# A change to a kernel

A Trainium2 kernel in raw Bass. Each change is traced through the code before it is run; then its result is given, and at the end why.

## The inputs

From the reference program:

~~~python
D_MODEL = 1024
BATCH = 1
SEQ = 512
DEPTH = 1
GLA_HEADS = 4
GLA_DK = 128
GLA_DV = 256
GLA_GATE_RANK = 16
GLA_TAU = 16.0
GLA_CHUNK = 64
NSA_HEADS = 8
NSA_GROUPS = 2
NSA_REP = NSA_HEADS // NSA_GROUPS
NSA_DH = 64
NSA_CMP_LEN = 32
NSA_CMP_STRIDE = 16
NSA_SLC_LEN = 64
NSA_N_SEL = 16
NSA_WINDOW = 512
NSA_Q_BLOCK = 128
D_FF = 2816
RMS_EPS = 1e-6
NEG = -1e30
GLA_QK_W = GLA_HEADS * GLA_DK
GLA_V_W = GLA_HEADS * GLA_DV
NSA_Q_W = NSA_HEADS * NSA_DH
NSA_KV_W = NSA_GROUPS * NSA_DH
NSA_GATE_W = NSA_HEADS * 3
IN_SPLITS = (GLA_QK_W, GLA_QK_W, GLA_V_W, GLA_V_W, GLA_GATE_RANK,
             NSA_Q_W, NSA_KV_W, NSA_KV_W, NSA_KV_W, NSA_KV_W, NSA_KV_W, NSA_KV_W,
             NSA_GATE_W, D_MODEL, D_MODEL)
IN_WIDTH = 4 * GLA_QK_W // 2 + 2 * GLA_V_W + GLA_GATE_RANK + NSA_Q_W + 6 * NSA_KV_W + NSA_GATE_W + 2 * D_MODEL
GRID_W = 64
D_MIX = D_MODEL
D_CONV = D_MIX // 2
D_ATTN = D_MIX - D_CONV
HEAD_DIM = 64
N_HEADS = D_ATTN // HEAD_DIM
CONV_WIDTH = 31
def setup_inputs(seed=0):
    out = dict(first_inputs(seed))
    for name, value in second_inputs(seed + 1).items():
        if name != "x":
            out[name + "_2"] = value
    return out
def setup_inputs(seed=0):
    import zlib
    import numpy as np
    out = dict(_drawn_inputs(seed))
    spreads = {}
    factors = {'nsa_cmp_pe_k': 8.0,
     'norm1_g_2': 8.0,
     'q_norm_g_2': 8.0,
     'k_norm_g_2': 8.0,
     'rpb_2': 8.0,
     'dw_bias_2': 20.001,
     'conv_ln_g_2': 29.197,
     'conv_ln_b_2': 31.276,
     'norm2_g_2': 5.865}
    for name, (base, spread) in spreads.items():
        noise = np.random.default_rng([zlib.crc32(name.encode()), seed]).standard_normal(out[name].shape)
        drawn = base * np.exp(spread * noise) if base else spread * noise
        out[name] = jnp.asarray(drawn.astype(out[name].dtype))
    for name, factor in factors.items():
        out[name] = (out[name] * factor).astype(out[name].dtype)
    return out
~~~

## The kernel

This version passes the check below. Parts that the changes do not touch are left out, as marked.

~~~python
import functools
from contextlib import ExitStack
import numpy as np
import concourse.bass as bass
from concourse import mybir
ALU = mybir.AluOpType
ACT = mybir.ActivationFunctionType
F32 = mybir.dt.float32
F32R = mybir.dt.float32r
I32 = mybir.dt.int32
AX = mybir.AxisListType
P = 128
S = 512
# ... lines 14 to 18 left out
EPS = 1e-6
NEG = -1e30
GH, DK, DV, RANK, TAU, CH = 4, 128, 256, 16, 16.0, 64
# ... lines 22 to 36 left out
GV, GQ, GK, MISC = 0, 8, 12, 16
# ... lines 38 to 46 left out
NBANK = 4
class Phase:
    def __init__(self, name, nt, k, c0, t0, b0):
        self.name, self.nt, self.k, self.c0, self.t0, self.b0 = name, nt, k, c0, t0, b0
# ... lines 51 to 87 left out
PV_COLS = [("g_mix_pre", KD), ("g_mix_post", KD), ("g_ffn_pre", KD), ("g_ffn_post", KD),
           ("g_norm1", KD), ("g_norm2", KD), ("b_alpha", GH), ("gla_g", DV // P),
# ... lines 90 to 96 left out
CT_COLS = [("ident", P), ("ones", P), ("sel", KD * NACH), ("reset", S), ("causal64", P), ("bias0", S), ("bias1", S),
# ... lines 98 to 103 left out
def constants():
# ... lines 105 to 110 left out
    put("ones", np.ones((P, P)))
# ... lines 112 to 137 left out
def two_blocks_kernel(nc, A):
    with ExitStack() as ctx:
# ... lines 140 to 142 left out
        def sem(name):
            if name not in sems:
                sems[name] = ctx.enter_context(nc.semaphore(name))
            return sems[name]
# ... lines 147 to 157 left out
        sq = sb("sq", [P, 2, S])
# ... lines 159 to 169 left out
        pj = sb("pj", [P, 35, S], F32, sc1)
# ... lines 171 to 186 left out
        with ExitStack() as gla:
            bT = sb("bT", [P, GH, S], F32, gla)
            qe = sb("qe", [P, S], F32, gla)
            ke = sb("ke", [P, S], F32, gla)
            kd = sb("kd", [P, S], F32, gla)
            kdS = sb("kdS", [P, TT, P], F32, gla)
            vS = sb("vS", [P, TT, DV], F32, gla)
            attnT = sb("attnT", [P, TT, P], F32, gla)
            st = sb("st", [P, NCH - 1, DV], F32, gla)
            dec = sb("dec", [P, NCH], F32, gla)
        with ExitStack() as nsa:
            sb("bT_kept", [P, GH, S], F32, nsa)
# ... lines 199 to 212 left out
        rs4 = [sq[:, 0, :], sq[:, 1, :], ssum[:], spare[:]]
        v_by_token = pj[:, GV:GV + 2 * TT, :].rearrange("p (t a) s -> p t (a s)", t=TT)
        sg = pj[:, 0:KD, :]
        sgn = pj[:, KD:2 * KD, :]
        zT = pj[:, KD:2 * KD, :]
# ... lines 218 to 245 left out
        B = [ctx.enter_context(nc.psum_tensor(f"bank{i}", [P, S], F32)) for i in range(8)]
# ... lines 247 to 255 left out
        ident, ones = cst("ident"), cst("ones")
# ... lines 257 to 279 left out
            if len(WINDOWS[j]) == 1:
                return gview_of(r)[:, 1 + br, i:i + 1, :]
            return gview_of(r)[:, 1 + br, i:last[1] + 1:last[1] - i, :] if last[0] == br else gview_of(r)[:, 1 + br:2 + last[0], i, :]
        def gview_of(r):
            return gates[:].rearrange("p i (g r b) -> p r b i g", g=NG, r=NR)[:, r]
        def upd_bank(c):
# ... lines 286 to 292 stand in the diff
        M_DONE = (1, 2, 4, 5)
        OG_ROOM = KD - sum(M_DRAIN)
        MBANK = (1, 7)
        SBANK, TBANK, OBANK = (2, 3), (0, 4), (5, 6)
        def over_slot(n):
            return keys[:, n - MISC, :]
        KX = {(0, 0, 0): over_slot(KCT), (0, 1, 0): over_slot(VCT), (0, 1, 1): over_slot(VST), (0, 0, 1): over_slot(KST),
              (1, 0, 0): over_slot(VWT), (1, 1, 0): keys_too[:], (1, 1, 1): over_slot(MISC), (1, 0, 1): over_slot(KWT)}
        KSRC = (pj[:, KST, :], pj[:, KWT, :])
# ... lines 302 to 311 left out
        def _(sp):
            def load(c_slot, c_wait, block0):
                if c_wait is not None:
                    sp.wait_ge(sem("w_lo"), c_wait)
                sp.dma_start(raw[:, c_slot, :], A["w"][:, bass.ds(block0 * P, CW)])\
# ... lines 317 to 352 left out
                sp.wait_ge(sem("bank_free"), NBANK + PH["dn2"].t0 + kt + 1)
# ... lines 354 to 356 left out
        def _(pool):
# ... lines 358 to 383 left out
            def head_root(h):
                pool.wait_ge(sem("gla_rs"), GH + h + 1)
                rs, t = rs4[h], nx[:]
                linked(pool.tensor_tensor(t, rs, rs, ALU.mult))
                linked(pool.tensor_tensor(t, t, bT[:, h, :], ALU.mult))
                linked(pool.tensor_scalar(t, t, -0.25, 0.75, ALU.mult, ALU.add))
                linked(pool.tensor_tensor(rs, rs, t, ALU.mult))
            def head_gated(h):
                for e in range(2):
                    o = pj[:, GQ + h if e == 0 else GK + h, :]
                    r_ = pj[:, GRR + 2 * h + e, :]
# ... lines 395 to 398 left out
            for h in range(GH):
                low((m + 2 * h) % 2, m + 2 * h + 1)
                head_gated(h)
                if h < GH - 1:
                    low((m + 2 * h + 1) % 2, m + 2 * h + 2)
                    head_root(h + 1)
            pool.wait_ge(sem("gla_fin"), 2 * GH)
            lows(m + 2 * GH - 1, PH["gu1"].c0 + 2)
# ... lines 407 to 410 left out
            def add_taps(t, n):
                for u in range(t, t + n):
                    pool.wait_ge(sem("conv_mul"), u + 1)
                    pool.wait_ge(sem("conv_add"), u + 1)
                    pool.tensor_tensor(yT[:, 3, :], yT[:, 3, :], tmp[:, u % 2, :], ALU.add)\
# ... lines 416 to 422 left out
        def _(act):
# ... lines 424 to 428 left out
                    act.wait_ge(sem("chunk_done"), used)
# ... lines 430 to 432 left out
                    act.wait_ge(sem("chunk_done"), it * p.nc4 + (p.c0 + j + 1))
# ... lines 434 to 437 left out
                act.wait_ge(sem("chunk_done"), it * p.nc4 + (p.c0 + j + 1))
# ... lines 439 to 442 left out
                act.wait_ge(sem("chunk_done"), it * per + (p.c0 + j + 1))
# ... lines 444 to 450 left out
                                act.wait_ge(sem("chunk_done"), it * p.nc4 + (p.c0 + q + 1))
# ... lines 452 to 472 left out
            def square(n, src, it=0, wait=None):
# ... lines 474 to 477 left out
                act.activation(sq[:, n % 2, :], src(), ACT.Square).then_inc(sem("sq_ready"), 1)
            def rsqrt(n, bank, width, summed, r=nr[:], guess=None):
                act.wait_ge(*summed)
                act.activation(r, bank, ACT.Ln, scale=1.0 / width, bias=vec("eps")).then_inc(sem("ln_ready"), 1)
                act.wait_ge(sem("ln_ready"), n)
                act.activation(r if guess is None else guess, r, ACT.Exp, scale=-0.5).then_inc(sem("nr_ready"), 1)
            def high_of_x(use, gain, ready=None, norm=None, beside=False, kts=range(KD)):
                for kt in kts:
                    if ready is not None:
                        act.wait_ge(sem(ready), kt + 1)
                    act.activation(aH[:, kt, :], xT[:, kt, :], ACT.Copy, scale=vec(gain, kt))\
# ... lines 489 to 500 left out
            def high_of_first(kt):
                act.wait_ge(sem(f"x_landed{kt if kt < 2 else kt // 2 * 2}"), 16)
                act.activation(aH[:, kt, :], xT[:, kt, :], ACT.Copy, scale=vec("g_mix_pre", kt)).then_inc(sem("h1_hi"), 1)
# ... lines 504 to 522 left out
            def group(p, base, tiles=4):
                for q in range(tiles * p.nc4 // 4):
                    ahead(p, base * p.nc4 // 4 + q)
# ... lines 526 to 552 left out
            group(p, 12)
# ... lines 554 to 561 left out
            def log_gate(h):
                act.wait_ge(sem("alpha_z"), h + 1)
                if h >= 2:
                    act.wait_ge(sem("b_ready"), h - 1)
                lnb = tmp[:, h % 2, :]
                act.activation(lnb, B[ALPHA_BANK[h]][:], ACT.Abs, bias=vec("b_alpha", h)).then_inc(sem("la_act"), 1)
                act.wait_ge(sem("la_act"), 3 * h + 1)
                act.activation(lnb, lnb, ACT.Exp, scale=-1.0).then_inc(sem("la_act"), 1)
                act.wait_ge(sem("la_act"), 3 * h + 2)
                act.activation(lnb, lnb, ACT.Ln, bias=1.0).then_inc(sem("la_act"), 1)
            log_gate(0)
            log_gate(1)
            group(p, 16, 2)
            act.wait_ge(sem("kin_ready"), 4)
            act.wait_ge(sem("v_S"), 2)
            high_of_keys(0)
            high_of_keys(1)
            group(p, 18, 2)
# ... lines 580 to 602 stand in the diff
                    act.activation(sq[:, e, :], B[e][:], ACT.Square).then_inc(sem("gla_sq"), 1)
            def queries(r):
# ... lines 605 to 617 stand in the diff
            def root_of_heads():
                act.wait_ge(sem("gla_head"), GH + 1)
                for h in range(GH):
                    act.activation(rs4[h], bT[:, h, :], ACT.Ln).then_inc(sem("gla_rs"), 1)
                for h in range(GH):
                    act.wait_ge(sem("gla_rs"), h + 1)
                    act.activation(rs4[h], rs4[h], ACT.Exp, scale=-0.5).then_inc(sem("gla_rs"), 1)
                act.preload_act_table_set("exp_and_others")
            def tanh_of_r(n):
                act.wait_ge(sem("bank_free"), NBANK + PH["mgn"].t0)
                if n >= 2:
                    act.wait_ge(sem("r_silu"), n - 1)
                act.activation(tmp[:, n % 2, :], pj[:, GRR + n, :], ACT.Tanh, scale=0.5).then_inc(sem("r_tanh"), 1)
            def probabilities(r, j):
                k = r * (PER_R - 1) + j - 1
                done = maxima_before(r, j)
                for g in range(NG):
                    for u, (_, _, cols) in enumerate(windows(j)):
# ... lines 636 to 638 left out
                        act.activation(p, p, ACT.Exp, scale=-1.0, bias=nmx[:, k % 2, u, g:g + 1],
                                       accum_out=rsum[:, k % 2, u, g:g + 1]).then_inc(sem("nsa_exp"), 1)
            def over_sums(r, j):
                k = r * (PER_R - 1) + j - 1
                act.wait_ge(sem("nsa_gsc"), k + 1)
                for g in range(NG):
                    for u, (_, _, cols) in enumerate(windows(j)):
                        p = pS[:, k % 2, g, cols]
                        act.activation(p, p, ACT.Copy, scale=gsc[:, k % 2, u, g:g + 1]).then_inc(sem("nsa_p"), 1)
            def heads_out(r):
                act.wait_ge(sem("nsa_pv"), (r + 1) * PER_R)
                act.activation(pj[:, NQ + r, :], B[OBANK[r % 2]][:], ACT.Copy).then_inc(sem("nsa_out"), 1)
            for s, (r, j) in enumerate(NSTEPS):
                if j == 0:
                    act.wait_ge(sem("cmp_sub"), r + 1)
                    act.activation(scS[:], scS[:], ACT.Exp, scale=2.0 ** -r).then_inc(sem("cmp_exp"), 1)
# ... lines 655 to 672 left out
            act.wait_ge(sem("gla_fin"), 2 * GH)
            act.wait_ge(sem("og_room"), 1)
            for kt in range(KD):
                if kt == OG_ROOM:
                    act.wait_ge(sem("chunk_done"), PH["mgn"].c0 + 2 * KD)
                act.activation(aH[:, kt, :], pj[:, GRR + kt, :], ACT.Copy).then_inc(sem("og_hi"), 1)
# ... lines 679 to 681 left out
                act.wait_ge(sem("bank_free"), NBANK + PH["mgn"].t0 + tiles)
                act.activation(dst, dst, ACT.Sigmoid).then_inc(sem("gates_mix"), 1)
            def gate_and_split():
                gate(sgn, 2 * KD)
                act.wait_ge(sem("nsa_out"), NR)
                for kt in range(KD // 2):
                    act.activation(onH[:, kt, :], pj[:, NQ + kt, :], ACT.Copy).then_inc(sem("on_hi"), 1)
            gemm(PH["pg"], mid=(lambda: gate(sg, KD), gate_and_split))
            def high_mix(it, t):
                act.wait_ge(sem("pn_mix"), it * 4 + (t + 1))
                act.activation(aH[:, bass.ds(it * 4 + t, 1), :], B[(PH["pn"].t0 + t) % NBANK][:].unsqueeze(1), ACT.Copy)\
# ... lines 693 to 706 left out
            def swiglu(p, before, norm, by_k=False):
                def silu(it, j):
                    act.wait_ge(sem("ff_gate"), it * 2 + (before + j + 1))
                    act.activation(sq[:, j, :], sq[:, j, :], ACT.Silu).then_inc(sem("ff_silu"), 1)
                def high_f(it, j):
                    act.wait_ge(sem("ff_f"), it * 2 + (before + j + 1))
                    act.activation(fH[:, bass.ds(it * 2 + j, 1), :], tmp[:, j, :].unsqueeze(1), ACT.Copy)\
# ... lines 714 to 754 left out
                act.wait_ge(sem("bank_free"), NBANK + p.t0 + t + 1)
# ... lines 756 to 759 left out
            def square_of_head(kind, pp):
# ... lines 761 to 764 left out
                act.activation(sq[:, "qk".index(kind), :], pk[:, slot_of(kind, pp), :], ACT.Square).then_inc(sem("qk_sq"), 1)
            def head_roots(pp):
# ... lines 767 to 769 left out
                act.activation(hroot, B[6][:, 0:4 * TT], ACT.Ln, scale=1.0 / DH, bias=vec("eps")).then_inc(sem("qk_ln"), 1)
                act.wait_ge(sem("qk_ln"), pp + 1)
                act.activation(hroot, hroot, ACT.Exp, scale=-0.5).then_inc(sem("qk_exp"), 1)
            def head_roots_wide(pp):
                act.wait_ge(sem("qk_root"), pp + 1)
                for of in range(2):
                    act.activation(hwide[:, of].rearrange("p t (h d) -> p t h d", h=2),
                                   hroot[:, 2 * TT * of:2 * TT * (of + 1)].rearrange("p (t h) -> p t h", h=2).unsqueeze(3)
                                   .to_broadcast([P, TT, 2, DH]),
                                   ACT.Copy, scale=(DH ** -0.5, 1.0)[of]).then_inc(sem("qk_wide"), 1)
            def probabilities(s):
                for hf in range(2):
                    act.wait_ge(sem("na_max"), 2 * s + hf + 1)
                    act.activation(p2[:, s % 3, hf, :], p2[:, s % 3, hf, :], ACT.Exp, scale=-1.0, bias=nm2[:, s, hf:hf + 1],
                                   accum_out=rs2[:, s, hf:hf + 1]).then_inc(sem("na_exp"), 1)
            def over_sums(s):
                act.wait_ge(sem("na_rec"), s + 1)
                for hf in range(2):
                    act.activation(p2[:, s % 3, hf, :], p2[:, s % 3, hf, :], ACT.Copy, scale=rs2[:, s, hf:hf + 1])\
# ... lines 789 to 795 left out
            def taps(u0, n):
                for u in range(u0, u0 + n):
                    act.wait_ge(sem("conv_add"), u)
                    act.activation(tmp[:, u % 2, :], up[:, 3, u:u + S], ACT.Copy, scale=pv[:, w + u:w + u + 1])\
# ... lines 800 to 810 left out
            for t in range(1, NT2):
# ... lines 812 to 835 left out
                if t == 4:
                    act.wait_ge(sem("conv_in"), 2)
                    act.activation(yT[:, 3, :], up[:, 3, 0:S], ACT.Identity, scale=pv[:, w:w + 1], bias=vec("dw_bias", 3))\
# ... lines 839 to 855 left out
            def tanh_of_conv(j):
                act.wait_ge(sem("conv_x"), j + 1)
                act.activation(sq[:, j % 2, :], yT[:, j, :], ACT.Tanh, scale=0.5).then_inc(sem("conv_tanh"), 1)
            def high_of_conv(j):
                act.wait_ge(sem("conv_silu"), j + 1)
                act.activation(aH[:, j, :], yT[:, j, :], ACT.Copy, scale=0.5).then_inc(sem("conv_hi"), 1)
# ... lines 862 to 890 left out
            def square_and_high(t):
                square(n5 + 4 + t, lambda: xT[:, t, :], wait=(sem("bank_free"), NBANK + q.t0 + t + 1))
                if t == 4:
                    act.wait_ge(sem("out2_conv"), 1)
                act.activation(aH[:, (t + 4) % KD, :], xT[:, t, :], ACT.Copy, scale=vec("g_norm2", t)).then_inc(sem("h4_hi"), 1)
# ... lines 896 to 909 left out
        def _(pe):
# ... lines 911 to 915 left out
                        pe.wait_ge(sem("bank_free"), it * 4 + (p.t0 + base + t + 1))
# ... lines 917 to 933 left out
                            mm.then_inc(sem("chunk_done"), 1)
# ... lines 935 to 950 left out
                        pe.wait_ge(sem("bank_free"), it * per + (NBANK + p.t0 + t - ago))
# ... lines 952 to 957 left out
                        mm.then_inc(sem("chunk_done"), 1)
                return mm
            def token_sums(out, src, start, stop):
                for t in range(TT):
                    mm = pe.matmul(out[:, t:t + 1], src[:, t * P:(t + 1) * P], ones[:, 0:1], start=start and t == 0, stop=stop,
                                   skip_group_check=True)
                return mm
            def total_with_last(used, bank):
# ... lines 966 to 968 left out
                token_sums(bank, sq[:, (used - 1) % 2, :], False, True).then_inc(sem("sum_ready"), 1)
            def idle_products(n):
                for _ in range(n):
                    pe.matmul(B[7][:], ones, ct[:, 0:S], start=True, stop=True, skip_group_check=True)
# ... lines 973 to 977 left out
            def total(used, bank):
                pe.wait_ge(sem("sq_used"), used)
                pe.matmul(bank[:], ones, ssum[:], start=True, stop=True).then_inc(sem("sum_ready"), 1)
# ... lines 981 to 985 left out
            def group(g, tiles=4, **kw):
                tile_products(p, 0, 4 * g, tiles, aH, aL, **kw)
            pe.wait_ge(sem("bank_free"), NBANK)
# ... lines 989 to 1008 left out
                    mm.then_inc(sem("chunk_done"), 1)
# ... lines 1010 to 1014 left out
                    pe.wait_ge(sem("bank_free"), NBANK + 1)
                tile_products(p, 0, t, 1, aH, aL, alone=B[in1_bank(t)], idle=True)
            group(2)
            pe.wait_ge(sem("ct_landed"), 48)
            pe.wait_ge(sem("bank_free"), NBANK + p.t0 + 8)
            for tile, bank, name in ((VST, B[4], "v_T"), (VWT, B[5], "v_T"), (MISC, B[6], "gate_T")):
                for t in range(TT):
                    mm = pe.transpose(bank[:, t * P:(t + 1) * P], pj[:, tile, t * P:(t + 1) * P], ident)
# ... lines 1023 to 1034 left out
                            pe.wait_ge(sem("bank_free"), p.t0 + 4 * g + t + 1)
# ... lines 1036 to 1040 left out
                        mm.then_inc(sem("chunk_done"), 1)
# ... lines 1042 to 1052 left out
            def log_gate(h):
                pe.matmul(B[ALPHA_BANK[h]][:], wa2[:, h * DK:(h + 1) * DK], pj[0:RANK, MISC, :], start=True, stop=True)\
                    .then_inc(sem("alpha_z"), 1)
            pe.wait_ge(sem("v_S"), 2)
            log_gate(0)
            log_gate(1)
# ... lines 1059 to 1061 left out
            pe.wait_ge(sem("b_ready"), 2)
# ... lines 1063 to 1067 left out
            group(5)
            log_gate(2)
            pe.wait_ge(sem("cmp_out"), 1 + NG)
            log_gate(3)
            group(6, 3)
            def head_of_gla(h, ago):
                at = [0]
                def gate_products():
                    n = R_UNITS[at[0]]
# ... lines 1077 to 1084 stand in the diff
                mm.then_inc(sem("gla_kdT"), 1)
                for t in range(TT):
                    c = slice(t * P, (t + 1) * P)
                    mm = pe.matmul(B[5][:, c], ke[:, c], qe[:, c], start=True, stop=True)
                mm.then_inc(sem("gla_s"), 1)
# ... lines 1090 to 1095 stand in the diff
                    r = slice((c % 2) * CH, (c % 2) * CH + CH)
                    pe.matmul(upd_bank(c), kdS[r, c // 2, :], vS[r, c // 2, :],
                              start=True, stop=True).then_inc(sem("gla_upd"), 1)
                gate_products()
                pe.wait_ge(sem("gla_att"), h + 1)
                pe.wait_ge(sem("gla_st"), h * (NCH - 1) + (NCH - 1))
                for e in range(2):
                    ec = slice(e * P, (e + 1) * P)
                    for t in range(TT):
                        pe.matmul(B[e][:, t * P:(t + 1) * P], vS[:, t, ec], attnT[:, t, :], start=True, stop=(t == 0),
                                  skip_group_check=True)
                        for c in (2 * t, 2 * t + 1):
                            if c:
                                cc = slice(c * CH, (c + 1) * CH)
                                mm = pe.matmul(B[e][:, cc], st[:, c - 1, ec], qe[:, cc], start=False, stop=True,
                                               skip_group_check=True)
# ... lines 1112 to 1118 stand in the diff
            vv = (vsS, vwS)
            rows = [slice(g * DH, (g + 1) * DH) for g in range(NG)]
            done = [0]
            def gate_products(n):
                for u in range(done[0], done[0] + n):
                    mm = beside(PH["mgn"], u // (4 * KD), 4, MBANK, (u % (4 * KD),), 1)
                    if u == 4 * KD * NR - sum(M_DRAIN) - 1:
                        mm.then_inc(sem("og_room"), 1)
                done[0] += n
# ... lines 1128 to 1179 left out
            pe.wait_ge(sem("bank_free"), NBANK + PH["mgn"].t0)
            for s in range(len(NSTEPS) + 2):
                if s == 0:
                    pe.wait_ge(sem("gla_raw"), GH)
                    gate_products(M_UNITS[0] - 1)
                    scores(0, 0, 0)
                    gate_products(1)
                elif s < len(NSTEPS):
                    scores(s, *NSTEPS[s])
                    if s == 1:
                        pe.wait_ge(sem("gla_head"), GH + 1)
                    gate_products((M_LAST if NSTEPS[s][0] == NR - 1 else M_UNITS)[NSTEPS[s][1]])
                elif s == len(NSTEPS):
                    gate_products(M_DRAIN[0])
# ... lines 1194 to 1197 left out
                if s == len(NSTEPS):
                    gate_products(M_DRAIN[1])
# ... lines 1200 to 1216 left out
                        pe.wait_ge(sem("bank_free"), p.t0 + t + 1)
# ... lines 1218 to 1223 left out
                    mm.then_inc(sem("chunk_done"), 1)
            for t in range(4, 8):
                if t == 6:
                    pe.wait_ge(sem("bank_free"), NBANK + p.t0 + 1)
# ... lines 1228 to 1237 left out
            def add_up(k):
                pe.wait_ge(sem("sq_ready"), 4 * KD + k + 1)
                pe.matmul(B[6][:], ones, sq[:, k % 2, :], start=(k == 0), stop=(k == KD - 1),
# ... lines 1241 to 1246 left out
            def head_sums(pp):
# ... lines 1248 to 1250 left out
                for of in range(2):
                    for t in range(TT):
                        c = 2 * (of * TT + t)
                        mm = pe.matmul(B[6][:, c:c + 2], sq[:, of, t * P:(t + 1) * P], cst("sel")[:, 0:2], start=True, stop=True,
# ... lines 1255 to 1271 left out
                    pe.wait_ge(sem("bank_free"), NBANK + PH["in2"].t0 + IN2.index(("v", pp)) + 1)
# ... lines 1273 to 1324 left out
            pe.wait_ge(sem("bank_free"), p.t0 + 1)
# ... lines 1326 to 1341 left out
            pe.wait_ge(sem("bank_free"), p.t0 + 2)
# ... lines 1343 to 1345 left out
            low_products(range(KD - 3, KD)).then_inc(sem("chunk_done"), 1)
# ... lines 1347 to 1350 left out
            mm.then_inc(sem("chunk_done"), 1)
            for t in range(2, NT2):
                if t >= 4:
                    pe.wait_ge(sem("bank_free"), NBANK + p.t0 + max(t - 1, 1))
                pe.wait_ge(sem("w_lo"), p.c0 + t + 1)
                for k in range(KD):
# ... lines 1357 to 1365 left out
                    if k == 4 and t == NT2 - 1:
                        pe.wait_ge(sem("ln_add"), 3)
                        pe.wait_ge(sem("conv_out"), 3)
                        pe.matmul(B[7][:], ones, ssum[:], start=True, stop=True).then_inc(sem("sum_ready"), 1)
# ... lines 1370 to 1378 left out
                mm.then_inc(sem("chunk_done"), 1)
            p = PH["out2"]
            seen = set()
            for n, (t, k) in enumerate(OUT2):
# ... lines 1383 to 1404 left out
                        pe.wait_ge(sem("bank_free"), NBANK + p.t0 - 1)
# ... lines 1406 to 1411 left out
                        pe.wait_ge(sem("bank_free"), NBANK + p.t0)
# ... lines 1413 to 1438 left out
                seen.add(t)
                if n % CB == CB - 1:
                    mm.then_inc(sem("chunk_done"), 1)
# ... lines 1442 to 1448 left out
        def _(dve):
# ... lines 1450 to 1455 left out
            dve.memset(nr[:, 0:1], 0.0).then_inc(sem("bank_free"), NBANK)
            for name, n in (("gla_head", 1), ("conv_add", 2), ("ff_fL", 2)):
                dve.sem_inc(sem(name), n)
            def newton(n, guess=nr):
# ... lines 1460 to 1463 left out
                link(dve.scalar_tensor_tensor(r, t, 1.5, guess[:], ALU.add, ALU.mult))
# ... lines 1465 to 1468 left out
            def add_square(n, it=0):
                dve.wait_ge(sem("sq_ready"), it * 4 + (n + 1))
                dve.wait_ge(sem("sq_used"), it * 4 + n)
                dve.tensor_tensor(ssum[:], ssum[:], sq[:, n % 2, :], ALU.add).then_inc(sem("sq_used"), 1)
            def norm(n, bank, guess=nr):
                dve.wait_ge(sem("ln_ready"), n)
                link(dve.tensor_scalar(nx[:], bank[:], 1.0 / D, EPS, ALU.mult, ALU.add))
                newton(n, guess)
            def token_root(n, bank, width, guess=root):
                dve.wait_ge(sem("ln_ready"), n)
                link(dve.tensor_scalar(root_x, narrow(bank), 1.0 / width, EPS, ALU.mult, ALU.add))
# ... lines 1480 to 1482 left out
                dve.scalar_tensor_tensor(root, root_t, 1.5, guess, ALU.add, ALU.mult).then_inc(sem("root_ready"), 1)
# ... lines 1484 to 1495 left out
                        dve.wait_ge(sem("chunk_done"), it * p.nc4 + (p.c0 + p.last_chunk(t)))
                        write(it, t, B[(p.t0 + t) % NBANK])
            def normed_to(dst):
                def write(it, t, bank):
                    dve.tensor_tensor(dst[:, bass.ds(it * 4 + t, 1), :], bank[:].unsqueeze(1), nr[:].unsqueeze(1), ALU.mult)\
                        .then_inc(sem("bank_free"), 1)
                return write
            def copy_and_square(p, dst, u):
                def write(it, t, bank):
                    dve.wait_ge(sem("sq_ready"), it * 4 + (u * KD + t + 1))
                    dve.tensor_scalar(dst[:, bass.ds(it * 4 + t, 1), :], bank[:].unsqueeze(1), 1.0, None, ALU.mult)\
                        .then_inc(sem("bank_free"), 1)
# ... lines 1508 to 1511 left out
                    dve.tensor_copy(dst[:, t, :], B[(p.t0 + t) % NBANK][:]).then_inc(sem("bank_free"), 1)
# ... lines 1513 to 1519 left out
            def add_first_squares(a, b):
                for n in range(a, b):
                    dve.wait_ge(sem("sq_ready"), n + 1)
                    dve.wait_ge(sem("sq_used"), n)
                    if n:
                        dve.tensor_tensor(ssum[:], ssum[:], B[6 + n % 2][:], ALU.add).then_inc(sem("sq_used"), 1)
# ... lines 1526 to 1538 left out
            def group(g, tiles=4, first=0):
                for t in range(4 * g + first, 4 * g + first + tiles):
                    dve.wait_ge(sem("chunk_done"), p.c0 + t + 1)
                    slot = t + IN1_FIRST if t < IN1_EARLY else t - IN1_EARLY
                    dve.tensor_tensor(pj[:, slot, :], B[(p.t0 + t) % NBANK][:], nr[:], ALU.mult)\
                        .then_inc(sem("bank_free"), 1)
            for t in range(8):
                dve.wait_ge(sem("chunk_done"), max(t + 1, 4))
                dve.tensor_tensor(pj[:, IN1_FIRST + t, :], B[in1_bank(t)][:], nr[:], ALU.mult).then_inc(sem("bank_free"), 1)
            dve.wait_ge(sem("bank_free"), NBANK + p.t0 + 8)
            for i, (tile, pe_name) in enumerate(((KCT, "pe_k"), (VCT, "pe_v"))):
                for a in range(CL // CST):
                    src = pj[:, tile, a * CST:a * CST + NCMP * CST].rearrange("p (n b) -> p b n", b=CST)
                    pos = pv[:, PV_AT[pe_name] + a * CST:PV_AT[pe_name] + (a + 1) * CST].unsqueeze(2)\
                        .to_broadcast([P, CST, NCMP])
                    dve.tensor_tensor(kin[i][:, a * CST:(a + 1) * CST, :], src, pos, ALU.add).then_inc(sem("kin_ready"), 1)
            group(2)
# ... lines 1556 to 1562 left out
                dve.wait_ge(sem("chunk_done"), p.c0 + 4 * g + 4)
                for t in range(TT):
                    dve.tensor_scalar(v_by_token[:, t, (g - 3) * S:(g - 2) * S], B[(p.t0 + 4 * g + t) % NBANK][:], root[:, t:t + 1],
                                      None, ALU.mult).then_inc(sem("bank_free"), 1)
            values_by_token(3)
            dve.wait_ge(sem("ct_landed"), 48)
            def log_gate(h):
                dve.wait_ge(sem("la_act"), 3 * h + 3)
                link(dve.tensor_scalar(bT[:, h, :], B[ALPHA_BANK[h]][:], vec("b_alpha", h), 0.0, ALU.add, ALU.min))
                link(dve.tensor_tensor(bT[:, h, :], bT[:, h, :], tmp[:, h % 2, :], ALU.subtract))
                dve.tensor_tensor_scan(bT[:, h, :], cst("reset"), bT[:, h, :], 0.0, ALU.mult, ALU.add)\
                    .then_inc(sem("b_ready"), 1)
            log_gate(0)
            log_gate(1)
            dve.memset(attnT[:], 0.0).then_inc(sem("attn_zero"), 1)
            values_by_token(4)
            def low_of_keys(br):
                for g in (1, 0):
                    rows, other = group_rows[g], group_rows[1 - g]
                    dve.wait_ge(sem("keys_hi"), 4 * br + 4)
                    if g == 0:
                        dve.wait_ge(sem("keys_lo"), 4 * br + 2)
                    for half in (other, rows):
                        dve.tensor_tensor(KX[br, g, 1][half], KSRC[br][rows], KX[br, g, 0][rows].bitcast(F32), ALU.subtract)\
                            .then_inc(sem("keys_lo"), 1)
                        if g == 0 and half is other:
                            dve.wait_ge(sem("keys_lo"), 4 * br + 3)
            low_of_keys(0)
# ... lines 1591 to 1596 left out
                    .then_inc(sem("cmp_out"), 1)
            dve.wait_ge(sem("cmp_out"), 1)
            for g, rows in enumerate(group_rows):
                for half in (rows, group_rows[1 - g]):
                    dve.tensor_copy(kcx[half, g, 0:NCP], kcT[rows, :]).then_inc(sem("keys_c"), 1)
                dve.wait_ge(sem("keys_c"), 4 * g + 2)
# ... lines 1603 to 1643 stand in the diff
                    if c == 0:
                        dve.tensor_copy(st[:, 0, :], u).then_inc(sem("gla_st"), 1)
                    else:
# ... lines 1647 to 1665 stand in the diff
                    dve.wait_ge(sem("nsa_qhi"), r * NG + g + 1)
                    dve.scalar_tensor_tensor(qst[group_rows[1 - g], r % 2, g, :], pj[rows, NQ + r, :], DH ** -0.5 * 2.0 ** r,
                                             qst[rows, r % 2, g, :].bitcast(F32), ALU.mult, ALU.subtract).then_inc(sem("nsa_qlo"), 1)
            low_of_queries(0)
            dve.wait_ge(sem("gates_ready"), 1)
            gview = gates[:].rearrange("p i (g r b) -> p r b i g", g=NG, r=NR)
            gcmp = gates[:].rearrange("p i (g r b) -> p b i g r", g=NG, r=NR)[:, 0]
            dve.tensor_tensor(gcmp, gcmp, maskc[:, :, :, 0:1].to_broadcast([P, TT, NG, NR]), ALU.mult).then_inc(sem("gates_valid"), 1)
            def compressed(r):
                for g in range(NG):
# ... lines 1676 to 1679 left out
                    dve.tensor_tensor(scS[:, :, g, :], parts[:, 0], biasc[:, :, g, :], ALU.add).then_inc(sem("cmp_half"), 1)
                    dve.wait_ge(sem("cmp_half"), r * NG + g + 1)
                    dve.tensor_tensor(scS[:, :, g, :], parts[:, 1], scS[:, :, g, :], ALU.add).then_inc(sem("nsa_max"), 1)
# ... lines 1683 to 1687 left out
            def compressed_over_sums(r):
                dve.wait_ge(sem("cmp_exp"), r + 1)
                dve.tensor_reduce(csum[:], scS[:], AX.X, ALU.add).then_inc(sem("cmp_dve"), 1)
# ... lines 1691 to 1698 left out
            def masked_max(r, j):
# ... lines 1700 to 1702 left out
                for g in range(NG):
                    dve.wait_ge(sem("nsa_s"), (r * PER_R + j) * NG + g + 1)
                    for u, (_, i, cols) in enumerate(windows(j)):
                        dve.tensor_tensor_reduce(out=pS[:, k % 2, g, cols], in0=B[SBANK[g]][:, cols], in1=biasg[g][:, S - (i + 1) * P:S],
                                                 scale=-2.0 ** -r, scalar=3e38, op0=ALU.add, op1=ALU.min,
# ... lines 1708 to 1725 left out
            def gate_out(r, t):
                if r * 4 + t == KD:
                    dve.wait_ge(sem("gla_fin"), 2 * GH)
                beside(PH["mgn"], r, 4, t, B[MBANK[t % 2]], 0)
            for s, (r, j) in enumerate(NSTEPS):
# ... lines 1731 to 1746 left out
                for n in SILU_AT.get(s, ()):
                    dve.wait_ge(sem("r_tanh"), n + 1)
                    dve.scalar_tensor_tensor(pj[:, GRR + n, :], tmp[:, n % 2, :], 1.0, pj[:, GRR + n, :], ALU.add, ALU.mult)\
                        .then_inc(sem("r_silu"), 1)
            copied(*NSTEPS[-1])
            dve.wait_ge(sem("gla_fin"), 2 * GH)
            low_of("og", lambda kt: pj[:, GRR + kt, :], range(KD))
            gate_out(NR - 1, 3)
            dve.wait_ge(sem("gates_mix"), 1)
            def times_gate(it, t, bank):
                s_ = sg[:, bass.ds(it * 4 + t, 1), :]
                dve.tensor_tensor(s_, bank[:], s_, ALU.mult).then_inc(sem("bank_free"), 1)
            evict(PH["pg"], times_gate, 0, 1)
            for kt in range(KD // 2):
                dve.wait_ge(sem("on_hi"), kt + 1)
                dve.tensor_tensor(onL[:, kt, :], pj[:, NQ + kt, :], onH[:, kt, :].bitcast(F32), ALU.subtract)\
# ... lines 1763 to 1767 left out
            def add_gated(t):
                p = PH["pn"]
                dve.wait_ge(sem("chunk_done"), p.c0 + t // 4 * p.nc4 + p.last_chunk(t % 4))
                dve.tensor_tensor(mix_bank(t), mix_bank(t), sgn[:, t, :], ALU.mult).then_inc(sem("pn_mul"), 1)
                dve.wait_ge(sem("pn_mul"), t + 1)
                dve.tensor_tensor(mix_bank(t), mix_bank(t), sg[:, t, :], ALU.add).then_inc(sem("pn_mix"), 1)
            def low_of_mix(t):
                dve.wait_ge(sem("mix1_hi"), t + 1)
                dve.tensor_tensor(aL[:, t, :], mix_bank(t), aH[:, t, :].bitcast(F32), ALU.subtract).then_inc(sem("bank_free"), 1)
# ... lines 1777 to 1783 left out
            def residual_and_low(src, gain, name, use, next_gain, spread, lows_last=False):
                dve.wait_ge(sem("root_spread"), spread)
                for kt in range(KD):
# ... lines 1787 to 1789 left out
                    dve.tensor_tensor(xT[:, kt, :], xT[:, kt, :], tmp[:, kt % 2, :], ALU.add).then_inc(sem(name), 1)
# ... lines 1791 to 1800 left out
            def swiglu_pair(p, before, it, j, gate_bank, up_bank, gate_done, up_done):
                dve.wait_ge(sem("chunk_done"), it * 4 + (p.c0 + gate_done))
                dve.wait_ge(sem("ff_fL"), it * 2 + (before + j + 1))
                dve.tensor_tensor(sq[:, j, :], gate_bank[:], nr[:], ALU.mult).then_inc(sem("bank_free"), 1)
                dve.wait_ge(sem("bank_free"), it * 4 + (NBANK + p.t0 + 2 * j + 1))
                dve.sem_inc(sem("ff_gate"), 1)
                dve.wait_ge(sem("chunk_done"), it * 4 + (p.c0 + up_done))
                dve.tensor_tensor(tmp[:, j, :], up_bank[:], nr[:], ALU.mult).then_inc(sem("bank_free"), 1)
                dve.wait_ge(sem("bank_free"), it * 4 + (NBANK + p.t0 + 2 * j + 2))
                dve.wait_ge(sem("ff_silu"), it * 2 + (before + j + 1))
                dve.tensor_tensor(tmp[:, j, :], tmp[:, j, :], sq[:, j, :], ALU.mult).then_inc(sem("ff_f"), 1)
                dve.wait_ge(sem("ff_fH"), it * 2 + (before + j + 1))
                dve.tensor_tensor(fL[:, bass.ds(it * 2 + j, 1), :], tmp[:, j, :].unsqueeze(1),
                                  fH[:, bass.ds(it * 2 + j, 1), :].bitcast(F32), ALU.subtract)\
# ... lines 1815 to 1836 left out
                dve.wait_ge(sem("chunk_done"), p.c0 + t + 1)
# ... lines 1838 to 1841 left out
                    dve.tensor_tensor(dst, bank, nr[:], ALU.mult).then_inc(sem("bank_free"), 1)
# ... lines 1843 to 1849 left out
                                  nrc[:].rearrange("p (c r) -> p c r", r=GR), ALU.mult).then_inc(sem("bank_free"), 1)
# ... lines 1851 to 1855 left out
            def taps(n):
                for _ in range(n):
# ... lines 1858 to 1860 left out
                    if u == 0:
# ... lines 1862 to 1864 left out
                        dve.tensor_scalar(B[7][:], up[:, c, 0:S], pv[:, w:w + 1], vec("dw_bias", c), ALU.mult, ALU.add)\
                            .then_inc(sem("conv_step"), 1)
                    else:
                        dve.wait_ge(sem("conv_step"), steps[0])
                        dve.scalar_tensor_tensor(B[7][:], up[:, c, u:u + S], pv[:, w + u:w + u + 1], B[7][:],
                                                 ALU.mult, ALU.add).then_inc(sem("conv_step"), 1)
                    steps[0] += 1
            def masked_max(s):
# ... lines 1873 to 1877 left out
                for hf in range(2):
# ... lines 1879 to 1882 left out
                    dve.tensor_tensor_reduce(out=p2[:, s % 3, hf, :], in0=src, in1=bmk[:, (0, 1, 1, 2)[i], 2 * pp + hf, :],
                                             scale=-1.0, scalar=3e38, op0=ALU.add, op1=ALU.min, accum_out=nm2[:, s, hf:hf + 1])\
# ... lines 1885 to 1893 left out
            def head_roots(pp):
                r, x, t = hroot, hroot_x, hroot_t
                dve.wait_ge(sem("qk_ln"), pp + 1)
                link(dve.tensor_scalar(x, B[6][:, 0:4 * TT], 1.0 / DH, EPS, ALU.mult, ALU.add))
# ... lines 1898 to 1900 left out
                dve.scalar_tensor_tensor(r, t, 1.5, r, ALU.add, ALU.mult).then_inc(sem("qk_root"), 1)
# ... lines 1902 to 1910 left out
            for t in range(1, NT2):
# ... lines 1912 to 1933 left out
                if t == 15:
                    dve.wait_ge(sem("conv_out"), 2)
                    dve.wait_ge(sem("sum_ready"), 4)
                    dve.tensor_tensor(ssum[:], yT[:, 0, :], yT[:, 1, :], ALU.add).then_inc(sem("ln_add"), 1)
# ... lines 1938 to 1940 left out
                if t == NT2 - 2:
                    dve.wait_ge(sem("conv_step"), 3 * TAPS)
                    dve.wait_ge(sem("ln_add"), 1)
                    dve.tensor_tensor(ssum[:], B[7][:], ssum[:], ALU.add).then_inc(sem("ln_add"), 1)
                    dve.wait_ge(sem("ln_add"), 2)
                    dve.wait_ge(sem("conv_add"), TAPS + 1)
                    dve.tensor_tensor(ssum[:], ssum[:], yT[:, 3, :], ALU.add).then_inc(sem("ln_add"), 1)
# ... lines 1948 to 1952 left out
            for j in range(4):
                dve.scalar_tensor_tensor(yT[:, j, :], B[7][:], -1.0 / S, yT[:, j, :], ALU.mult, ALU.add)\
# ... lines 1955 to 1957 left out
            dve.tensor_tensor(ssum[:], sq[:, 0, :], sq[:, 1, :], ALU.add).then_inc(sem("sq_used"), 2)
# ... lines 1959 to 1968 left out
            def scaled(j):
# ... lines 1970 to 1972 left out
                dve.tensor_scalar(yT[:, j, :], yT[:, j, :], vec("ln_b", j), None, ALU.add).then_inc(sem("conv_x"), 1)
            def silu_of_conv(j):
                dve.wait_ge(sem("conv_tanh"), j + 1)
                dve.scalar_tensor_tensor(yT[:, j, :], sq[:, j % 2, :], 1.0, yT[:, j, :], ALU.add, ALU.mult)\
# ... lines 1977 to 2015 left out
            def add_attended(t):
# ... lines 2017 to 2019 left out
                    dve.wait_ge(sem("chunk_done"), p.c0 + {3: 5, 5: 6, 6: 7, 7: 8}[t])
                dve.tensor_tensor(xT[:, t, :], B[OUT2_BANK[t]][:], xT[:, t, :], ALU.add).then_inc(sem("bank_free"), 1)
# ... lines 2022 to 2042 left out
            for t in range(KD):
                dve.wait_ge(sem("chunk_done"), p.c0 + (t // 4) * p.nc4 + p.last_chunk(t % 4))
                dve.tensor_tensor(xT[:, t, :], B[(p.t0 + t) % NBANK][:], xT[:, t, :], ALU.add).then_inc(sem("bank_free"), 1)
def lay_out(inputs):
# ... lines 2047 to 2054 left out
    at = np.cumsum([0, GH * DK, GH * DK, GH * DV, GH * DV, RANK, NH * DH] + 6 * [NG * DH] + [gw, D, D])
# ... lines 2056 to 2081 left out
    pvs = {"g_mix_pre": cols(f["norm_mix_pre"]), "g_mix_post": cols(f["norm_mix_post"]),
# ... lines 2083 to 2089 left out
           "eps": np.full((P, 1), EPS, np.float32)}
# ... lines 2091 to 2110 left out
~~~

## The check

Each version is built for the chip and then run in the instruction-level simulator with its race detector on. The run must end, and the outputs must be finite and agree with the reference within bounds. A version can fail by a data race, a semaphore race, a deadlock, NaN or inf, wrong values, a read of memory that it has not written, or a refusal by the build. The simulator fills memory that was never written with NaN and refuses most reads of bytes that still belong to an earlier tile.

## Change 1, to the kernel above

~~~diff
--- before.py
+++ after.py
@@ -286,7 +286,7 @@
             half = (c // 2) % 2
             return (B[6], B[7], B[4], B[2])[2 * (c // 4) + c % 2][:, half * DV:(half + 1) * DV]
         ALPHA_BANK = (4, 5, 4, 6)
-        R_UNITS = (7, 1, 5, 3)
+        R_UNITS = (3, 5, 8)
         M_UNITS = (4, 4, 8, 4, 6, 6)
         M_LAST = (4, 4, 8, 4, 5, 4)
         M_DRAIN = (1, 2)
@@ -580,23 +580,25 @@
             group(p, 20)
             log_gate(2)
             log_gate(3)
-            group(p, 24, 2)
-            act.wait_ge(sem("bank_free"), NBANK + p.t0 + 24)
-            act.wait_ge(sem("b_ready"), GH)
-            def factors_of_gla(h):
+            def key_factors(h):
                 bh = bT[:, bass.ds(h, 1), :]
-                act.wait_ge(sem("gla_head"), h + 1)
+                act.activation(ke[:], bh, ACT.Exp, scale=-1 / TAU).then_inc(sem("gla_exp"), 1)
+                act.wait_ge(sem("gla_dif"), h + 1)
+                act.activation(kd[:], kd[:], ACT.Exp, scale=1 / TAU).then_inc(sem("gla_exp"), 1)
+            def query_factors(h):
+                bh = bT[:, bass.ds(h, 1), :]
                 act.activation(qe[:], bh, ACT.Exp, scale=1 / TAU).then_inc(sem("gla_exp"), 1)
-                act.activation(ke[:], bh, ACT.Exp, scale=-1 / TAU).then_inc(sem("gla_exp"), 1)
                 act.activation(dec[:], bT[:, bass.ds(h, 1), CH - 1::CH], ACT.Exp, scale=1 / TAU)\
                     .then_inc(sem("gla_exp"), 1)
-                act.wait_ge(sem("gla_dif"), h + 1)
-                act.activation(kd[:], kd[:], ACT.Exp, scale=1 / TAU).then_inc(sem("gla_exp"), 1)
+            def values_of_gla(h):
                 act.activation(vS[:], v_by_token[:, :, bass.ds(h * DV, DV)], ACT.Copy).then_inc(sem("gla_vS"), 1)
-            def head_of_gla(h):
+            def head_of_gla(h, more):
                 act.wait_ge(sem("gla_kdT"), h + 1)
                 act.activation(kdS[:], B[4][:].rearrange("p (t e) -> p t e", t=TT), ACT.Copy)\
                     .then_inc(sem("gla_kdS"), 1)
+                if more:
+                    act.wait_ge(sem("gla_s"), h + 1)
+                    key_factors(h + 1)
                 ahead_beside(PH["r"], 0, h, 2)
                 for e in range(2):
                     act.wait_ge(sem("gla_o"), h * 2 + (e + 1))
@@ -605,13 +607,18 @@
                 for g, rows in enumerate(group_rows):
                     act.activation(qst[rows, r % 2, g, :], pj[rows, NQ + r, :], ACT.Copy, scale=DH ** -0.5 * 2.0 ** r)\
                         .then_inc(sem("nsa_qhi"), 1)
-            factors_of_gla(0)
-            group(p, 26, 1)
+            act.wait_ge(sem("b_ready"), 1)
+            key_factors(0)
+            query_factors(0)
+            group(p, 24, 1)
+            values_of_gla(0)
+            group(p, 25, 2)
             with act.Fori(0, GH - 1) as h:
-                head_of_gla(h)
+                head_of_gla(h, True)
+                query_factors(h + 1)
+                values_of_gla(h + 1)
                 ahead_beside(PH["r"], 1, h, 2)
-                factors_of_gla(h + 1)
-            head_of_gla(GH - 1)
+            head_of_gla(GH - 1, False)
             queries(0)
             act.wait_ge(sem("nsa_qlo"), 1)
             ahead_beside(PH["r"], 1, GH - 1, 2)
@@ -1077,8 +1084,6 @@
                     first = sum(R_UNITS[:at[0]])
                     beside(PH["r"], h, 2, (3,), range(first, first + n), ago if first == 0 else 0)
                     at[0] += 1
-                gate_products()
-                pe.wait_ge(sem("gla_head"), h + 1)
                 pe.wait_ge(sem("gla_qk"), h * 3 + 3)
                 for t in range(TT):
                     mm = pe.transpose(B[4][:, t * P:(t + 1) * P], kd[:, t * P:(t + 1) * P], ident)
@@ -1090,6 +1095,7 @@
                 gate_products()
                 pe.wait_ge(sem("gla_vS"), h + 1)
                 pe.wait_ge(sem("gla_kdS"), h + 1)
+                pe.wait_ge(sem("gla_head"), h + 1)
                 if ago:
                     pe.wait_ge(sem("bank_free"), NBANK + PH["r"].t0)
                 for c in range(NCH - 1):
@@ -1112,7 +1118,7 @@
                     mm.then_inc(sem("gla_o"), 1)
                 gate_products()
                 pe.wait_ge(sem("gla_sqs"), h + 1)
-                pe.matmul(B[4][:], ones, sq[:, 0, :], start=True, stop=True).then_inc(sem("gla_ms"), 1)
+                pe.matmul(B[2][:], ones, sq[:, 0, :], start=True, stop=True).then_inc(sem("gla_ms"), 1)
             head_of_gla(0, 3)
             with pe.Fori(1, GH) as h:
                 head_of_gla(h, 0)
@@ -1603,41 +1609,49 @@
                 for half in (rows, group_rows[1 - g]):
                     dve.tensor_tensor(kcx[half, g, NCP:], kcT[rows, :], kcx[rows, g, 0:NCP].bitcast(F32), ALU.subtract)\
                         .then_inc(sem("keys_c"), 1)
-            group(5)
-            log_gate(2)
-            log_gate(3)
-            group(6, 1)
-            low_of_keys(1)
-            group(6, 1, 1)
-            dve.wait_ge(sem("bank_free"), NBANK + p.t0 + 24)
-            dve.wait_ge(sem("b_ready"), GH)
             def beside(p, it, per, t, bank, first):
                 dve.wait_ge(sem("chunk_done"), it * per + (p.c0 + t + 1))
                 dve.tensor_tensor(pj[:, bass.ds(it * per + (first + t), 1), :], bank[:].unsqueeze(1), nr[:].unsqueeze(1), ALU.mult)\
                     .then_inc(sem("bank_free"), 1)
             def gate_tile(h, t):
                 beside(PH["r"], h, 2, t, B[3], GRR)
-            def factors_of_gla(h):
+            def differences(h):
                 bh = bT[:, bass.ds(h, 1), :].rearrange("p o (n c) -> p (o n) c", c=CH)
                 dve.tensor_tensor(kd[:].rearrange("p (n c) -> p n c", c=CH),
                                   bh[:, :, CH - 1:CH].to_broadcast([P, NCH, CH]), bh, ALU.subtract)\
                     .then_inc(sem("gla_dif"), 1)
+            def keys_of_gla(h):
+                dve.wait_ge(sem("gla_exp"), h * 4 + 1)
+                dve.tensor_tensor(ke[:], pj[:, bass.ds(h + GK, 1), :], ke[:], ALU.mult).then_inc(sem("gla_qk"), 1)
+                dve.wait_ge(sem("gla_exp"), h * 4 + 2)
+                dve.tensor_tensor(kd[:], pj[:, bass.ds(h + GK, 1), :], kd[:], ALU.mult).then_inc(sem("gla_qk"), 1)
+            def queries_of_gla(h):
                 dve.wait_ge(sem("gla_exp"), h * 4 + 3)
                 dve.scalar_tensor_tensor(qe[:], pj[:, bass.ds(h + GQ, 1), :], DK ** -0.5, qe[:], ALU.mult, ALU.mult)\
                     .then_inc(sem("gla_qk"), 1)
-                dve.tensor_tensor(ke[:], pj[:, bass.ds(h + GK, 1), :], ke[:], ALU.mult).then_inc(sem("gla_qk"), 1)
-                dve.wait_ge(sem("gla_exp"), h * 4 + 4)
-                dve.tensor_tensor(kd[:], pj[:, bass.ds(h + GK, 1), :], kd[:], ALU.mult).then_inc(sem("gla_qk"), 1)
-            factors_of_gla(0)
-            group(6, 1, 2)
+            group(5)
+            dve.wait_ge(sem("b_ready"), 1)
+            differences(0)
+            log_gate(2)
+            log_gate(3)
+            group(6, 1)
+            dve.wait_ge(sem("bank_free"), NBANK + p.t0 + 24)
+            keys_of_gla(0)
+            queries_of_gla(0)
+            low_of_keys(1)
+            group(6, 2, 1)
+            dve.wait_ge(sem("b_ready"), GH)
             dve.wait_ge(sem("bank_free"), NBANK + PH["r"].t0)
             dve.wait_ge(sem("attn_zero"), 1)
-            def head_of_gla(h):
+            def head_of_gla(h, more):
                 dve.wait_ge(sem("gla_s"), h + 1)
                 dve.sem_inc(sem("dve_held"), 1)
                 dve.copy_predicated(attnT[:], cst("causal64").bitcast(I32).unsqueeze(1).to_broadcast([P, TT, P]),
                                     B[5][:].rearrange("p (t c) -> p t c", t=TT)).then_inc(sem("gla_att"), 1)
-                gate_tile(h, 0)
+                if more:
+                    dve.wait_ge(sem("gla_kdT"), h + 1)
+                    differences(h + 1)
+                dve.wait_ge(sem("gla_exp"), h * 4 + 4)
                 for c in range(NCH - 1):
                     u = upd_bank(c)
                     dve.wait_ge(sem("gla_upd"), h * (NCH - 1) + min(NCH - 1, 4 * (c // 4) + 3 + c % 2))
@@ -1647,19 +1661,23 @@
                         dve.wait_ge(sem("gla_st"), h * (NCH - 1) + c)
                         dve.scalar_tensor_tensor(st[:, c, :], st[:, c - 1, :], dec[:, c:c + 1], u, ALU.mult, ALU.add)\
                             .then_inc(sem("gla_st"), 1)
+                if more:
+                    keys_of_gla(h + 1)
+                gate_tile(h, 0)
                 dve.wait_ge(sem("gla_sq"), h * 2 + 2)
                 dve.tensor_tensor(sq[:, 0, :], sq[:, 0, :], sq[:, 1, :], ALU.add).then_inc(sem("gla_sqs"), 1)
+                if more:
+                    queries_of_gla(h + 1)
                 dve.wait_ge(sem("gla_qk"), h * 3 + 3)
                 dve.tensor_scalar(pj[:, bass.ds(h + GQ, 1), :], B[0][:].unsqueeze(1), vec("gla_g", 0), None, ALU.mult)
                 dve.tensor_scalar(pj[:, bass.ds(h + GK, 1), :], B[1][:].unsqueeze(1), vec("gla_g", 1), None, ALU.mult).then_inc(sem("gla_raw"), 1)
                 gate_tile(h, 1)
                 dve.wait_ge(sem("gla_ms"), h + 1)
-                dve.tensor_scalar(bT[:, bass.ds(h, 1), :], B[4][:], 1.0 / DV, EPS, ALU.mult, ALU.add)\
+                dve.tensor_scalar(bT[:, bass.ds(h, 1), :], B[2][:], 1.0 / DV, EPS, ALU.mult, ALU.add)\
                     .then_inc(sem("gla_head"), 1)
             with dve.Fori(0, GH - 1) as h:
-                head_of_gla(h)
-                factors_of_gla(h + 1)
-            head_of_gla(GH - 1)
+                head_of_gla(h, True)
+            head_of_gla(GH - 1, False)
             dve.wait_ge(sem("gla_head"), GH + 1)
             def low_of_queries(r):
                 for g, rows in enumerate(group_rows):
~~~

### Trace

1. Hunks in order.
 - `R_UNITS` becomes (3, 5, 8), with PE `gate_products()` called three times per head (bank B[3]).
 - ACT `factors_of_gla` splits into `key_factors` (ke, kd), `query_factors` (qe, dec) and `values_of_gla` (vS). The ACT waits on `bank_free` +24, `b_ready` GH and `gla_head` go.
 - ACT `head_of_gla(h, more)` waits `gla_s`, then runs `key_factors(h + 1)`. The prologue and loop are reordered.
 - PE: the `gla_head` wait moves after the `gla_kdS` wait. The mean-square product moves from B[4] to B[2].
 - DVE: `differences`, `keys_of_gla` and `queries_of_gla` replace `factors_of_gla`. The prologue is reordered around `group(6, ...)`, `low_of_keys(1)` and the `bank_free` wait.
 - DVE head: `differences(h + 1)` comes early, a `gla_exp` h*4+4 wait precedes the states, and keys and queries of h+1 are interleaved. B[2] is read for bT.

2. `R_UNITS`: 3+5+8 = 16, as 7+1+5+3 = 16. Units 0..7 belong to tile 0 and 8..15 to tile 1. Tile 1 starts in the third call, after `ahead_beside(PH["r"], 0, h, 2)` can have run. With `ago` 3, head 0's first wait is NBANK + r.t0 - 3, which is tile 23, the last holder of B[3]. Closed.

3. `gla_exp` counts: per head ke=1, kd=2, qe=3, dec=4. DVE waits h*4+1 for ke, +2 for kd, +3 for qe and +4 before `dec`. For h=0 these are 1, 2, 3, 4; for h=3 they are 13, 14, 15, 16. `gla_qk` gets three per head, matching PE's `h * 3 + 3`. Closed.

4. Can ke or kd of h+1 overwrite data in use? `differences(h + 1)` waits `gla_kdT` h+1, so the transposes have read kd. ACT waits `gla_s` h+1 before rewriting ke, and `gla_dif` h+2 before exponentiating kd. qe and dec are rewritten after ACT's `gla_o` h*2+2. PE issued those products after `gla_st` h*7+7, so the states are done with dec. vS follows the same `gla_o`. Closed.

5. Does ACT read bT before it is written? `key_factors(0)` waits `b_ready` 1. Head 1's ke read follows ACT's own wait on `b_ready` 2 in `log_gate(3)`. Head 2's read follows `gla_s` 2, hence head 1's `gla_qk`, issued by DVE after its `b_ready` GH wait. `values_of_gla(0)` reads columns 0..255, written by `values_by_token(3)` ahead of DVE's `log_gate(0)`. Closed for the printed order.

6. Banks. B[2] holds updates c=5 and, by the formula, c=7; NCH-1 = 7 gives c=0..6. The mean-square product follows `gla_sqs`, which DVE issues after all the states. The next head's updates wait `gla_head` h+1, which with the initial `sem_inc` of 1 means head h-1 has read B[2]. B[4] transposes of head h+1 wait for its `gla_qk`, issued after the states of h read B[4]; updates into B[4] wait `gla_kdS`. B[0] and B[1] are covered by the same moved `gla_head` wait, which precedes their products. sq is rewritten by ACT after the next `gla_o`, also past that wait. Closed.

7. Deadlock? In head 0, PE gives kdT and s. DVE does attnT and differences(1). ACT does kdS, then key factors(1), after `gla_dif` 2. PE updates; DVE states, then keys(1), then `gate_tile(0, 0)`, which frees B[3] for PE's third call. PE's `gla_o` comes before that call, so ACT reaches `query_factors(1)`. DVE's `queries_of_gla(1)` needs only that. Tile 1 and `gla_ms` follow. In the last head `more` is False and no step of head 4 is awaited. No cycle appears; the unprinted `ahead` body keeps its call order.

8. DVE prologue: which tiles feed head 0? Tiles t < IN1_EARLY go to `t + IN1_FIRST`, the others to `t - IN1_EARLY`. The constants are left out, but the layout pins them. The projection has 27 tiles: 8 v, 4 q, 4 k, 1 misc, 4 NSA q and 6 NSA k/v. PE's `group(6, 3)` ends at t=26. GV, GQ, GK, MISC are 0, 8, 12, 16, and groups 3 and 4 (t=12..19) fill the v slots 0..7. Filling slots 8..26 without a hole from t=0..11 and t=20..26 requires IN1_EARLY=12 and IN1_FIRST=15: t=0 is slot 15, t=20..23 are GQ slots 8..11, and t=24..26 are GK slots 12..14.

9. Who writes `pj[:, GK + 0, :]`, slot 12? `group(6, 1)` on DVE, t=24. Its increment brings `bank_free` to NBANK + p.t0 + 25: eight early tiles give +8, as the wait after them states, group 2 gives +12, the v tiles +20, group 5 +24, and t=24 +25.

10. New order: `group(6, 1)`, `dve.wait_ge(sem("bank_free"), NBANK + p.t0 + 24)`, `keys_of_gla(0)`. The wait is met with t=23 finished and does not require t=24. The next wait is `gla_exp` 1, raised by ACT's ke exponential. ACT reaches that from `group(p, 20)`, the log gates and `b_ready` 1; it precedes ACT's `gla_dif` wait, and `gla_dif` 1 was itself issued before `group(6, 1)`. Nothing in that chain depends on t=24 completing.

11. So `dve.tensor_tensor(ke[:], pj[:, bass.ds(h + GK, 1), :], ke[:], ALU.mult)` with h=0 reads the slot that the immediately preceding DVE engine instruction writes, with no semaphore tying them. Does DVE queue order save it? The Trainium skill's VectorE page says the DRAIN does not make a same-engine read-after-write safe, and that the tail of a just-written tile was read stale. Queue order does not close it.

12. Why did the old order escape? There `low_of_keys(1)` stood between t=24 and the factors, and its waits on `keys_lo` 4*1+2 and 4*1+3 require DVE instructions issued after t=24 to have finished. The new order places `low_of_keys(1)` after the keys. The old +24 wait never covered slot 12 by itself. The kd multiply also waits only `gla_exp` 2, from ACT work that does not depend on t=24.

13. Others: t=20 (slot 8) is covered by +24. Slots 13 and 14 are read after the `bank_free` NBANK + r.t0 wait. `low_of_keys(1)` waits `keys_hi` 8 from ACT work issued earlier.

14. Ranking: head rotation, counts and bank moves hold. The fault met first is the unordered write and read of `pj` slot 12 on DVE at head 0. The forecast is a data race report, resting on the slot mapping derived in step 8.

Verdict before the run: it fails with a data race (chance of passing: 22 in 100).

### Result

The version failed with a data race.

~~~text
RaceCondition: Single-core race (core 0)
READ(pj) without proper synchronization with prior op WRITE(pj) which is DVE instruction #85, but this READ is only synchronized with DVE instructions through #83.
Prior Instruction I-8669 : DVE TensorTensor wait:S[chunk_done]>=25 out=[dt.float32@pj_set+6144:[[17920, 128], [1, 512]]] in=[dt.float32@bank0_set:[[512, 128], [1, 512]], dt.float32@nr_set:[[512, 128], [1, 512]]] op=AluOpType.mult  update:S[bank_free]++1
Current Instruction I-8672 : DVE TensorTensor wait:S[gla_exp]>=1 out=[dt.float32@ke_set:[[512, 128], [1, 512]]] in=[dt.float32@pj_set+6144:[[17920, 128], [1, 512]], dt.float32@ke_set:[[512, 128], [1, 512]]] op=AluOpType.mult  update:S[gla_qk]++1
~~~

## Trying a fix

Step 11 found it: I-8669, DVE #85, waiting `chunk_done` 25, is `group(6, 1)` writing slot 12. I-8672, the `ke` product waiting `gla_exp` 1, reads that slot knowing only DVE #83. As step 9 counts, the wait must ask for 25; it stands before the `kd` product too.

~~~diff
--- before.py
+++ after.py
@@ -1636,5 +1636,5 @@
             log_gate(3)
             group(6, 1)
-            dve.wait_ge(sem("bank_free"), NBANK + p.t0 + 24)
+            dve.wait_ge(sem("bank_free"), NBANK + p.t0 + 25)
             keys_of_gla(0)
             queries_of_gla(0)
~~~

Twenty-five evictions include tile 24, so both head 0 key products, and the query product behind them, read finished slots. The awaited increment belongs to an instruction already issued by `group(6, 1)` on the same engine, so the wait adds no cycle and changes no count. Later heads stay behind the `PH["r"].t0` wait. The main risk is a second fault in the rotated loop, which this early race could have hidden. Chance of passing: 80 in 100.

The patched version passed the check.

The pass confirms that a wait for the twenty-fifth eviction orders the slot 12 write before both key products of head 0, and the rotated loop drew no further report; the patched version was not run on a chip. The patch cures the fault and keeps the whole change. It gives up only the chance that the first key product starts before the eviction of t=24 has finished.

## Why change 1 failed

The rule that decides the case is on the Trainium skill's VectorE page: the DRAIN between two DVE instructions does not make a same-engine read-after-write safe. Before the change, `low_of_keys(1)` stood between the pair, and its waits for `keys_lo` 6 and 7 needed later DVE instructions to finish.

The skill's measured stale cases are a scalar operand and a read of a tile's tail. Whether this full-tile read would go stale on a chip is unclear (not run).

The trace in hindsight. The forecast before the first run was right. Steps 9 to 11 decided it, and they hold. Step 8 derived the slot mapping because the constants are left out; the message's offset 6144 = 12 × 512 confirms it for t=24. The kd multiply of step 12 reads the same slot, and the patched version orders it through the same +25 wait. The passing run also leaves standing the bank and deadlock closures of steps 6 and 7, the latter resting on an unprinted `ahead` body.

To carry over. When a reorder puts a DVE read directly behind the DVE write of the same slot, count whether a wait between them needs that write's own increment or that of a later DVE instruction, and look for unrelated waits that used to order the pair.
